# A change to a kernel

A Trainium2 kernel in raw Bass. Each change is traced through the code before it is run; then its result is given, and at the end why.

## The inputs

From the reference program:

~~~python
D_MODEL = 1024
BATCH = 1
SEQ = 256
DEPTH = 2
DEC_BATCH = 8
DEC_SEQ = 1
PAST_LEN = 256
PAGE_SIZE = 128
S5_WIDTH = D_MODEL // 4
S5_GROUP = 16
S5_GROUPS = S5_WIDTH // S5_GROUP
S5_STATE = 64
SB_HEADS = 4
SB_HEAD_DIM = 64
SB_WIDTH = SB_HEADS * SB_HEAD_DIM
SB_BLOCK = 128
SB_BIAS_INIT = -7.0
RET_WIDTH = D_MODEL - S5_WIDTH - SB_WIDTH
RET_HEADS = 4
RET_DV = RET_WIDTH // RET_HEADS
RET_DK = RET_DV // 2
RET_QK = RET_HEADS * RET_DK
RET_CHUNK = 128
ROPE_BASE = 10000.0
D_FF = 2816
CONV_W = 3
LN_EPS = 1e-5
RMS_EPS = 1e-6
ALPHA = (2.0 * DEPTH) ** 0.25
BETA = (8.0 * DEPTH) ** -0.25
SPLITS = [S5_WIDTH, SB_WIDTH, SB_WIDTH, SB_WIDTH, RET_QK, RET_QK, RET_WIDTH, RET_WIDTH]
D_IN = sum(SPLITS)
kernel_name = "hybrid_s5_stickbreak_retention_convffn_step"
F32 = jnp.float32
~~~

The reference program's inputs, by name, type and shape:

~~~text
x_prompt: float32 [1, 256, 1024]
x_sample: float32 [8, 1, 1024]
cache_k: float32 [2, 20, 128, 4, 64]
cache_v: float32 [2, 20, 128, 4, 64]
state_s5_re: float32 [2, 8, 16, 64]
state_s5_im: float32 [2, 8, 16, 64]
state_ret: float32 [2, 8, 4, 64, 128]
state_conv: float32 [2, 8, 2, 5632]
page_table: int32 [8, 2]
ln_in_g: float32 [1024]
ln_in_b: float32 [1024]
w_in: float32 [2, 1024, 2560]
s5_lambda_re: float32 [2, 16, 64]
s5_lambda_im: float32 [2, 16, 64]
s5_log_step: float32 [2, 16]
s5_b_re: float32 [2, 16, 64, 16]
s5_b_im: float32 [2, 16, 64, 16]
s5_c_re: float32 [2, 16, 16, 64]
s5_c_im: float32 [2, 16, 16, 64]
s5_d: float32 [2, 256]
s5_w_glu: float32 [2, 256, 256]
norm_a_g: float32 [2, 256]
norm_b_g: float32 [2, 256]
sb_logit_bias: float32 [2, 4]
ret_gn_g: float32 [2, 512]
ret_gn_b: float32 [2, 512]
w_out: float32 [2, 1024, 1024]
ln1_g: float32 [2, 1024]
ln1_b: float32 [2, 1024]
ffn_w_up: float32 [2, 1024, 5632]
ffn_conv_w: float32 [2, 3, 5632]
ffn_conv_b: float32 [2, 5632]
ffn_w_down: float32 [2, 2816, 1024]
ln2_g: float32 [2, 1024]
ln2_b: float32 [2, 1024]
~~~

## The kernel

This version passes the check below. Parts that the changes do not touch are left out, as marked.

~~~python
import math
from contextlib import ExitStack
import numpy as np
import concourse.bass as bass
from concourse import mybir
F32 = mybir.dt.float32
F32R = mybir.dt.float32r
ALU = mybir.AluOpType
ACT = mybir.ActivationFunctionType
P = 128
SEQ, NS = 256, 8
T = SEQ + NS
DEPTH, D_MODEL, D_FF = 2, 1024, 2816
KT = D_MODEL // P
FT = D_FF // P
HEADS, DH, DV = 4, 64, 128
# ... lines 17 to 19 left out
J = 8
HJ = J // 2
DEC = 384
U, QB_, KB, VB_, QC, KC, VC, GC = 0, 2, 4, 6, 8, 10, 12, 16
N_IN, N_OUT, N_UP = 20, KT, 2 * FT
N_DOWN = KT * FT // 8
UNITS = N_IN + N_OUT + N_UP + N_DOWN
RING = 5
RAW, RAW_UP = 3, 2
RAWS = [RAW, RAW_UP, RAW, RAW_UP]
GB = T + 2
UP = N_IN + N_OUT
SPLIT = [i for i in range(N_IN, UNITS) if not UP <= i < UP + RAW_UP]
SPLITS = len(SPLIT)
SRING = 4
# ... lines 35 to 44 stand in the diff
       "tails": 10, "c1": 11, "glu": 13, "inner": 13, "kt": 13, "values": 14, "sv": 14, "rsq": 14, "vt": 15,
       "rt": 15, "yt": 15, "out": 16, "vb": 17, "gmean": 17, "rms": 17, "gvar": 18}]
PER = {"norm_a_g": 2, "norm_b_g": 2, "gn_g": 4, "gn_b": 4, "ln1_g": 8, "ln1_b": 8, "ln2_g": 8,
# ... lines 48 to 53 left out
N_VEC = 2 * KT + DEPTH * PER_LAYER
CONSTS = ["mean_v", "mean_d", "ident", "tri", "ones", "mask", "mean_w"]
LOG_GAMMA = np.log1p(-np.exp2(-5.0 - np.arange(HEADS)))
TWO_PI = 2.0 * math.pi
TWO_PI_HI = float(np.float32(6.28125))
TWO_PI_LO = TWO_PI - TWO_PI_HI
# ... lines 60 to 62 left out
ROUND_15 = 1.5 * 2.0**8
def hybrid_step(nc, A, O):
    with ExitStack() as ctx:
        sems = {}
        def S(name):
            if name not in sems:
                sems[name] = ctx.enter_context(nc.semaphore(name))
            return sems[name]
        place = {}
        here = [-(-nc.sbuf_base // 64) * 64]
        def at(name, shape, over=None, dt=F32):
            size = int(np.prod(shape[1:])) * 4
            if over is None:
                place[name] = here[0]
                here[0] += -(-size // 32) * 32
            else:
                place[name] = place[over[0]] + 4 * over[1]
            return nc.alloc_sbuf_tensor_at(name, shape, dt, offset=place[name])
# ... lines 81 to 102 left out
        BR, BI, P1, P2, P3, P4 = (work[:, i] for i in range(6))
# ... lines 104 to 106 left out
        turn = at("turn", [P, 2, HJ, T])
        rg = turn[:, 0]
        tabs = [(turn[:, 0, :, 0:SEQ], turn[:, 1, :, 0:SEQ]), None]
        RI = at("RI", [P, HEADS, DEC])
        KD = at("KD", [P, 2, 256])
        VT = at("VT", [P, 2, HEADS * DV])
        VBt = at("VBt", [P, 2, 256])
# ... lines 114 to 128 stand in the diff
        yg = at("yg", [P, 2, T])
        yb = at("yb", [P, 2, T])
        sq2 = at("sq2", [P, 2, T])
# ... lines 132 to 135 left out
        acc = at("acc", [P, 2, T])
        rms2 = at("rms2", [P, 2, T], over=("sqt", 0))
        ysb = at("ysb", [P, 2, 256], over=("sqt", 0))
        sqa = at("sqa", [P, 2, T], over=("acc", 0))
# ... lines 140 to 160 left out
        C = {n: cst[:, i] for i, n in enumerate(CONSTS)}
        ps = ctx.enter_context(nc.psum_tensor("ps", [P, 8, 512], F32))
        def pv(L, name, i=0, n=1):
# ... lines 164 to 174 left out
            def did(self, ins, name=None):
                name = name or self.own
                ins.then_inc(S(name), 1)
                self.n[name] = self.n.get(name, 0) + 1
                self.last = (name, self.n[name])
            def settle(self):
                if self.last:
                    self.eng.wait_ge(S(self.last[0]), self.last[1])
        def need(eng, name, L, k):
# ... lines 184 to 191 stand in the diff
                "vb": 2, "vbev": 2, "rin": 4, "ri": 4, "rstate": 1, "rso": 1, "srg": 1, "sr": 1, "qs": 5,
                "rsq": 1, "otev": 1, "rot": 1, "osamp": 1, "ro": 4, "oev": 4, "gmean": 4, "gd": 4, "gsq": 4,
# ... lines 194 to 203 left out
        def wait_low(eng, L, i):
            mine = [u for u in SPLIT if by_pool(u) == by_pool(i)]
            eng.wait_ge(S("w_lo_pool" if by_pool(i) else "w_lo_dve"), L * len(mine) + mine.index(i) + 1)
# ... lines 207 to 215 left out
        def _(sp):
            sp.dma_start(cst[:, 0:2], A["cst"][:, 0:2]).then_inc(S("ld_means"), 16)
            sp.dma_start(z[:, 0:KT // 2], A["xT"][:, 0:KT // 2]).then_inc(S("ld_xa"), 16)
            sp.dma_start(z[:, KT // 2:], A["xT"][:, KT // 2:]).then_inc(S("ld_xb"), 16)
# ... lines 220 to 226 stand in the diff
                    sp.dma_start(s5in[:], A["s5in"][L]).then_inc(S("ld_s5in"), 16)
                    sp.dma_start(s5b[:], A["s5b"][L]).then_inc(S("ld_s5b"), 16)
                sp.dma_start(s5c[:], A["s5c"][L]).then_inc(S("ld_s5c"), 16)
                sp.dma_start(s5x0[:], A["s5x0"][L]).then_inc(S("ld_x0"), 16)
                sp.dma_start(wglu[:], A["wglu"][L]).then_inc(S("ld_wglu"), 16)
            def unit(L, i):
                n = L * UNITS + i
                if n >= RING:
                    former = n - RING
                    if former % UNITS in SPLIT:
                        wait_low(sp, former // UNITS, former % UNITS)
                    else:
                        sp.wait_ge(S("used"), former + 1)
                sp.dma_start(ring[:, ring_slot(n)], A["units"][n]).then_inc(S(f"ld_w{ring_slot(n)}"), 16)
            def pages(L, what, part=0, parts=1):
                n = NS * PAGES // parts
                for s in range(part * n, (part + 1) * n):
                    idx = sp.value_load(pidx[0:1, s:s + 1], min_val=0, max_val=POOL - 1)
                    src = A[what][L][bass.ds(idx, 1)].rearrange("a p c -> p (a c)")
                    sp.dma_start(kv[:, s // PAGES, s % PAGES], src).then_inc(S("ld_kv"), 16)
            for L in range(DEPTH):
                for i in range(4):
                    unit(L, i)
                    if L == 0 and i == 0:
                        sp.dma_start(s5b[:], A["s5b"][0]).then_inc(S("ld_s5b"), 16)
                        sp.dma_start(vec[:, 2 * KT:], A["vec"][:, 2 * KT:]).then_inc(S("ld_vec"), 16)
                if L == 0:
                    layer_params(0)
                    sp.dma_start(pidx[:], A["pages"]).then_inc(S("ld_pages"), 16)
                    sp.dma_start(cst[:, 2:], A["cst"][:, 2:]).then_inc(S("ld_cst"), 16)
                    sp.dma_start(rope[:], A["rope"]).then_inc(S("ld_tabs"), 16)
                    sp.dma_start(dtab[:], A["dtab"]).then_inc(S("ld_tabs"), 16)
                    sp.dma_start(kdec[:], A["kdec"]).then_inc(S("ld_tabs"), 16)
                    sp.dma_start(gam[:], A["gam"]).then_inc(S("ld_tabs"), 16)
                    sp.wait_ge(S("ld_pages"), 16)
                else:
                    sp.wait_ge(S("used"), UNITS * L)
                    need(sp, "spre", L - 1, 1)
                    sp.wait_ge(S("st_prev"), 16 * L)
                for i in range(4, 13):
# ... lines 267 to 269 left out
                    if i == 8:
                        sp.dma_start(SR[:], A["sret"][L]).then_inc(S("ld_sr"), 16)
                sp.dma_start(prev[:], A["prev"][L]).then_inc(S("ld_prev"), 16)
# ... lines 273 to 279 left out
            for t in (0, KT // 2):
                need(sp, "x", DEPTH, t + KT // 2)
                sp.dma_start(O["y"][:, t:t + KT // 2], x[:, t:t + KT // 2]).then_inc(S("st_y"), 16)
            sp.wait_ge(S("st_y"), 32)
        @block.tensor
        def _(pe):
            E = Engine(pe, "pe_step")
            mm = nc.tensor.matmul
# ... lines 288 to 304 left out
            def split_product(out, i, b, hi, lo, start, stop):
                wh, wl = w_hi[:, split_slot(i), b], w_lo[:, split_slot(i), b]
                mm(out, wh, hi, start=start, stop=False)
                mm(out, wh, lo, start=False, stop=False)
                return mm(out, wl, hi, start=False, stop=stop)
            def ln_shift(q):
                bank = claim(4, "lnd", q, KT)
                E.did(mm(bank[:, 0:T], C["mean_v"], z[:, 0], start=True, stop=True), "lnc")
            def sum_banks(q):
                if q < 2 * DEPTH:
# ... lines 315 to 321 stand in the diff
            def ln_last(q, b1, b2):
                needq(pe, "lnd", q, KT)
                E.did(mm(b1[:, 0:T], C["mean_d"], z[:, KT - 1], start=False, stop=True), "lnmean")
                needq(pe, "lnsq", q, KT)
                E.did(mm(b2[:, 0:T], C["mean_d"], sqt[:, (KT - 1) % 3], start=False, stop=True), "lnvar")
            def ln_sums(q):
                b1, b2 = sum_banks(q)
                ln_most(q, b1, b2)
                ln_last(q, b1, b2)
            def raw_unit(q, i):
                return q // 2 * UNITS + (UP if q % 2 else 0) + i
            def raw_tile(q, i, k, out):
                ins = mm(out[:, 0:GB], ring[:, ring_slot(raw_unit(q, i)), k], zgs[q % 2][:, k], start=(k == 0),
# ... lines 335 to 337 left out
            def raw_first(q):
                out = claim(0, "rawh", q, 1)
                unit_ready(raw_unit(q, 0))
                if q == 0:
                    b1, b2 = sum_banks(q)
# ... lines 343 to 350 stand in the diff
                else:
                    for k in range(KT):
                        if k == 5:
                            b1, b2 = sum_banks(q)
                            ln_most(q, b1, b2)
                            ln_last(q, b1, b2)
                        needq(pe, "zg", q, k + 1)
                        raw_tile(q, 0, k, out)
            def raw_next(q, i):
                out = claim(i, "rawh", q, i + 1)
                unit_ready(raw_unit(q, i))
# ... lines 362 to 383 stand in the diff
                need(pe, "gelu", L, 1)
                pe.wait_ge(S("ld_wglu"), 16 * (L + 1))
                for m in range(2):
                    bank = claim(2 + m, "sig", L, 1)
                    for k in range(2):
                        ins = mm(bank[:, 0:T], wglu[:, k, m * P:(m + 1) * P], yg[:, k],
# ... lines 390 to 405 left out
            def v_samples(L):
                for half in range(2):
                    bank = claim(2 + half, "vbev", L, half + 1)
                    for b in range(4):
                        for h in range(HEADS):
                            v = hb[:, VC + h, SEQ + 4 * half + b:SEQ + 4 * half + b + 1].to_broadcast([P, 32])
                            ins = mm(bank[32 * h:32 * h + 32, b * DV:(b + 1) * DV], v, C["ident"], start=True, stop=True,
                                     tile_position=(0, 32 * h))
# ... lines 414 to 448 left out
            def ret_samples(L):
# ... lines 450 to 455 left out
                for bl in range(2):
                    for half in range(2):
                        for g in range(4):
                            ins = mm(bank[32 * g:32 * g + HEADS, bl * DV:(bl + 1) * DV], qsd[:, half, 2 * g + bl],
                                     SR[:, 2 * g + bl, half], start=(half == 0), stop=(half == 1),
                                     tile_position=(0, 32 * g))
# ... lines 462 to 501 left out
            def sb_sample_scores(L):
                need(pe, "qb", L, 2)
                pe.wait_ge(S("ld_kv"), 16 * NS * PAGES * (2 * L + 1))
# ... lines 505 to 532 left out
            def sb_values(L):
                need(pe, "w", L, 1)
                need(pe, "vbt", L, 1)
                for ht in range(2):
                    bank = claim(6 + ht, "ybev", L, ht + 1)
                    for h in (2 * ht, 2 * ht + 1):
# ... lines 539 to 541 left out
                        mm(o[:, 0:SEQ], VBt[:, 0, 64 * h:64 * h + 64], w0, start=True, stop=False,
                           tile_position=(0, r))
                        ins = mm(o[:, P:SEQ], VBt[:, 1, 64 * h:64 * h + 64], w1, start=False, stop=True,
                                 tile_position=(0, r))
                    E.did(ins, "sby")
            def sb_sample_values(L):
                need(pe, "w", L, 1)
                pe.wait_ge(S("ld_kv"), 16 * NS * PAGES * (2 * L + 2))
# ... lines 550 to 569 left out
            for L in range(DEPTH):
# ... lines 571 to 632 left out
                for k in range(KT):
                    for i in range(3):
                        if k == 0:
                            wait_low(pe, L, N_IN + i)
# ... lines 637 to 640 left out
                for i in range(3, N_OUT):
                    out = claim(OUT_AT[i % 4], "z", L, i + 1)[:, 0:T]
                    wait_low(pe, L, N_IN + i)
# ... lines 644 to 680 left out
        def down_done(eng, L, m):
# ... lines 682 to 684 left out
            else:
                ends = [q for q in range(KT) if ((q + 1) * FT) % 8 != 0]
                eng.wait_ge(S("down"), L * len(ends) + ends.index(m) + 1)
        def branch_done(L, k):
            return [("cata", L, k + 1), ("catb", L, k - 1), ("catc", L, k - 3)][min(k // 2, 2)]
        def bcast(ap, shape, axis):
            return ap.unsqueeze(axis).to_broadcast(shape)
        @block.scalar
        def _(act):
# ... lines 694 to 704 left out
            def logs():
                nc.scalar.preload_act_table_set("natural_log_exp_and_others")
# ... lines 707 to 725 left out
            def ln_scaled(q, gb, between):
                zg = zgs[q % 2]
                E.did(nc.scalar.copy(zg[:, :, T:GB], gb.rearrange("p (c k) -> p k c", c=2)))
                E.settle()
                for t in range(KT):
                    needq(act, "lnd", q, t + 1)
                    E.did(f(zg[:, t, 0:T], z[:, t], ACT.Identity, scale=gb[:, t:t + 1]), "zg")
                    square(q, t)
                    between(t)
                rate(q)
            def ln_in(L):
                q = 2 * L
                correction = corrections(q)
                if L == 0:
                    act.wait_ge(S("ld_vec0"), 16)
                    gb = vec[:, 0:2 * KT]
                else:
                    logs()
# ... lines 744 to 754 stand in the diff
                    E.did(f(x[:, t], z[:, t], ACT.Identity, scale=gb[:, t:t + 1], bias=gb[:, KT + t:KT + t + 1]), "x")
                    if t == 3:
# ... lines 757 to 766 stand in the diff
                gb = pv(L, "ln1_g", 0, 2 * KT)
                logs()
                needq(act, "xn", q - 1, KT)
                act.wait_ge(S("st_kv"), 16 * (L + 1))
                def between(t):
                    if t == 2:
                        split_hi(L, N_IN + 7)
                    if t in (4, 5):
                        split_hi(L, UP + RAW_UP + t - 4)
                ln_scaled(q, gb, between)
                act.wait_ge(S("st_sr"), 16 * (L + 1))
                def upper(t):
                    if t % 2 == 0:
                        need(act, "xe", L, t // 2 + 1)
                    else:
                        act.wait_ge(S("xo"), L * KT // 2 + t // 2 + 1)
                    E.did(nc.scalar.copy(x_hi[:, t], x[:, t]), "x_hi")
                for t in range(1, KT, 2):
                    needq(act, "xn", q, t + 1)
                    E.did(f(x[:, t], z[:, t], ACT.Identity, scale=gb[:, t:t + 1], bias=gb[:, KT + t:KT + t + 1]), "xo")
                    upper(t - 1)
                    upper(t)
                for i in range(RAW_UP):
                    correction(i)
# ... lines 791 to 797 stand in the diff
                f(p[:, jj], steps[:], ACT.Identity, scale=hi)
                f(q[:, jj], steps[:], ACT.Identity, scale=hi, bias=rnd[:])
                E.did(f(low[:, jj], steps[:], ACT.Identity, scale=lo), "turns1")
            def ln_end():
                q = 2 * DEPTH
                logs()
# ... lines 804 to 808 left out
                g, b = pv(DEPTH - 1, "ln2_g", 0, 8), pv(DEPTH - 1, "ln2_b", 0, 8)
# ... lines 810 to 812 left out
            def s5_params(L, part):
                act.wait_ge(S("ld_s5in"), 16 * (L + 1))
                if part == 0:
                    act.wait_ge(S("s5par_v"), 3 * L + 1)
# ... lines 817 to 823 stand in the diff
                    E.did(f(disc[:, 6], disc[:, 7], ACT.Sin, bias=halfpi[:], scale=-1.0), "s5par_a")
            def s5_tables(L, hf):
                need(act, "tph", L, hf + 1)
                TC, TS = tabs[hf]
                if (L, hf) != (1, 0):
                    E.did(f(TC, TS, ACT.Abs))
                    E.settle()
                E.did(f(TS, TS, ACT.Sin, scale=TWO_PI_IN), "tab")
                E.did(f(TC, TC, ACT.Sin, bias=halfpi[:], scale=-TWO_PI_IN), "tab")
            def neg_c(L):
                act.wait_ge(S("ld_s5c"), 16 * (L + 1))
                E.did(nc.scalar.mul(s5c[:, 1], s5c[:, 1], -1.0), "cneg")
# ... lines 836 to 874 left out
            act.dma_start(s5in[:], A["s5in"][0]).then_inc(S("ld_s5in"), 16)
# ... lines 876 to 881 left out
            for L in range(DEPTH):
                at_ = AT[L]
                ln_in(L)
                for i in range(RAW, N_IN):
# ... lines 886 to 888 left out
                    E.did(nc.scalar.copy(hb[:, i], ps[:, in_bank(i), 0:T]), "in_evac")
                    if i == 3:
                        E.settle()
                        needr(act, "rawh", 2 * L, RAW)
                        need(act, "qz0", L, 1)
                        for c in range(2):
                            r = slice(64 * c, 64 * c + 64)
                            E.did(nc.scalar.copy(qz[r, :, c:c + 103:34].rearrange("p g (b h) -> p g b h", b=2),
                                                 hb[r, QB_:QB_ + 2, SEQ:T].rearrange("p h (g b) -> p g b h", b=2)),
                                  "qb")
                    for hf in range(2):
# ... lines 900 to 907 stand in the diff
                                s5_turns_up(L, jj)
                    if i == at_["ss"]:
# ... lines 910 to 913 left out
                    if i == at_["sc"]:
# ... lines 915 to 1014 left out
                for d in range(4, N_DOWN):
                    split_hi(L, UP + N_UP + d)
# ... lines 1017 to 1022 stand in the diff
                        if d == 20:
                            s5_tables(L + 1, 0)
            ln_end()
            for name in ("st_kv", "st_rso", "st_sr"):
                act.wait_ge(S(name), 16 * DEPTH)
        @block.vector
        def _(dve):
            E = Engine(dve, "dve_step")
            tt, ts, stt = nc.vector.tensor_tensor, nc.vector.tensor_scalar, nc.vector.scalar_tensor_tensor
            cp = nc.vector.tensor_copy
# ... lines 1033 to 1039 left out
            def seq(*makers):
                for m in makers:
                    E.settle()
                    E.did(m())
            def ln_diff(q, t):
# ... lines 1045 to 1051 stand in the diff
            def raw_columns(q, i):
                tile_done(dve, q // 2, (UP if q % 2 else 0) + i)
                E.did(cp(gcol[:, i], ps[:, i, T:GB]), "gcol")
# ... lines 1055 to 1058 left out
            def raw_add(q, i):
                needr(dve, "rawv", q, i + 1)
                E.settle()
                E.did(tt(raw_out(q, i), raw_out(q, i), sqt[:, i], ALU.add), "rawh")
# ... lines 1063 to 1147 left out
            def split_lo(L, i):
                need(dve, "w_hi", L, SPLIT.index(i) + 1)
                slot = split_slot(i)
                E.did(tt(w_lo[:, slot], ring[:, ring_slot(L * UNITS + i)], w_hi[:, slot].bitcast(F32), ALU.subtract),
                      "w_lo_dve")
            def gated(L, p):
                need(dve, "fs", L, p + 1)
# ... lines 1155 to 1164 stand in the diff
                seq(lambda: tt(t0, li, dt, ALU.mult))
# ... lines 1166 to 1217 stand in the diff
                q, p = tabs[hf]
                st = bcast(steps[:], [P, HJ, SEQ], 1)
                fh = bcast(fhi[:, hf * HJ:(hf + 1) * HJ], [P, HJ, SEQ], 2)
                fl = bcast(flo[:, hf * HJ:(hf + 1) * HJ], [P, HJ, SEQ], 2)
                if part in (0, None):
                    seq(lambda: tt(p, st, fh, ALU.mult),
                        lambda: ts(q, p, ROUND, -ROUND, ALU.add, ALU.add))
                if part in (1, None):
                    seq(lambda: tt(p, p, q, ALU.subtract),
                        lambda: tt(q, st, fl, ALU.mult))
                if part in (2, None):
                    seq(lambda: tt(p, p, q, ALU.add),
                        lambda: ts(q, p, ROUND, -ROUND, ALU.add, ALU.add))
                if part in (3, None):
                    E.settle()
                    E.did(tt(p, p, q, ALU.subtract), "tph" if L == 0 else None)
                    if L > 0:
                        E.settle()
                        E.did(stt(q, p, -1.0, p, ALU.mult, ALU.max), "tph")
            def s5_turns_down(L):
                q, p = tabs[1]
                need(dve, "turns1", L, HJ)
                E.settle()
                E.did(stt(p, q, -ROUND, p, ALU.add, ALU.subtract))
                seq(lambda: tt(p, low[:], p, ALU.subtract),
# ... lines 1243 to 1249 stand in the diff
                    dve.wait_ge(S("ld_x0"), 16 * (L + 1))
                jr = slice(hf * HJ, (hf + 1) * HJ)
                ar, ai = bcast(are[:, jr], [P, HJ, NS], 2), bcast(aim[:, jr], [P, HJ, NS], 2)
                x0r, x0i = s5x0[:, 0, jr], s5x0[:, 1, jr]
                E.did(tt(stmp[:, 0], ar, x0r, ALU.mult))
                E.did(tt(stmp[:, 1], ai, x0i, ALU.mult))
                E.did(tt(stmp[:, 2], ar, x0i, ALU.mult))
                E.did(tt(stmp[:, 3], ai, x0r, ALU.mult), "dve_x0")
                E.settle()
                E.did(tt(stmp[:, 0], stmp[:, 0], stmp[:, 1], ALU.subtract))
                E.did(tt(stmp[:, 2], stmp[:, 2], stmp[:, 3], ALU.add))
            def s5_pre(L, hf):
                TC, TS = tabs[hf]
                need(dve, "tab", L, 2 * hf + 2)
                need(dve, "buev", L, 2 * hf + 1)
                E.did(tt(P2[:, :, tm], TC, BR[:, :, tm], ALU.mult))
                E.did(tt(P4[:, :, tm], TS, BR[:, :, tm], ALU.mult))
                need(dve, "buev", L, 2 * hf + 2)
                E.settle()
                if hf == 1:
# ... lines 1270 to 1277 stand in the diff
                E.settle()
                for jj in range(HJ):
# ... lines 1280 to 1285 stand in the diff
                E.settle()
                E.did(tt(P2[:, :, tm], TC, BR[:, :, tm], ALU.mult))
                E.did(tt(P1[:, :, tm], TS, BI[:, :, tm], ALU.mult))
                E.did(tt(P4[:, :, tm], TS, BR[:, :, tm], ALU.mult))
                E.did(tt(P3[:, :, tm], TC, BI[:, :, tm], ALU.mult), "s5rd")
                E.settle()
# ... lines 1292 to 1301 stand in the diff
                need(dve, "in_evac", L, KC + 2 - RAW)
                qk = hb[:, QC:QC + 4]
                E.settle()
                E.did(tt(P2[:], qk, bcast(rope[:, 1], [P, 4, T], 1), ALU.mult))
                E.settle()
                E.did(tt(qk, qk, bcast(rope[:, 0], [P, 4, T], 1), ALU.mult))
                E.settle()
                halves, turned = (v.rearrange("p (a s) t -> p a s t", s=2) for v in (qk, P2[:]))
                E.did(tt(halves[:, :, 0], halves[:, :, 0], turned[:, :, 1], ALU.subtract))
                E.did(tt(halves[:, :, 1], halves[:, :, 1], turned[:, :, 0], ALU.add), "qk")
# ... lines 1312 to 1317 left out
            def sample_out(L):
# ... lines 1319 to 1324 left out
                turned = ps[:, 6, 0:2 * P].rearrange("p (b g r) -> p r g b", b=2, g=4)[:, 0:HEADS]
# ... lines 1326 to 1378 left out
            def sb_sample_out(L):
                need(dve, "yst", L, 1)
                turned = ps[:, 3].rearrange("p (b h g r) -> p h g b r", b=2, h=2, g=4)
# ... lines 1382 to 1405 left out
            def s5_skip(L, hf):
                need(dve, "s5y", L, hf + 1)
                E.did(stt(yd[:, hf], hb[:, U + hf], pv(L, "s5_d", hf), ps[:, 2, 0:T], ALU.mult, ALU.add), "yd")
# ... lines 1409 to 1411 left out
            def s5_cat(L):
                need(dve, "rmsr", L, 1)
                for t in range(2):
                    E.did(stt(hb[:, U + t], yg[:, t], pv(L, "norm_a_g", t), rms2[:, 0], ALU.mult, ALU.mult), "cata")
            def residual(L, first, i):
# ... lines 1417 to 1453 stand in the diff
                sb_third(L)
                s5_skip(L, 1)
                rotary(L)
                sb_mask(L)
# ... lines 1458 to 1463 stand in the diff
                gn_center(L)
                ret_states(L, range(NS // 2))
                s5_cat(L)
                sb_cat(L)
                split_lo(L, N_IN + 2)
# ... lines 1469 to 1504 left out
                for i in range(N_UP):
# ... lines 1506 to 1508 left out
                    E.did(cp(cout[:, i], bank[:, SEQ - 2:T]))
                    E.did(stt(c[:, 1:SEQ], bank[:, 0:SEQ - 1], pv(L, "cw1", i), c[:, 1:SEQ], ALU.mult, ALU.add))
                    E.did(tt(c[:, SEQ:T], c[:, SEQ:T], spre[:, i], ALU.add))
                    E.settle()
                    E.did(stt(c[:, 2:SEQ], bank[:, 0:SEQ - 2], pv(L, "cw0", i), c[:, 2:SEQ], ALU.mult, ALU.add),
# ... lines 1514 to 1516 left out
                    if not by_pool(UP + i + 4):
                        split_lo(L, UP + i + 4)
# ... lines 1519 to 1528 stand in the diff
                    while done < KT and (FT * (done + 1) - 1) // 8 == d:
                        i = done
# ... lines 1531 to 1538 left out
                if L + 1 < DEPTH:
# ... lines 1540 to 1542 left out
        def _(pool):
            E = Engine(pool, "pool_step")
            tt = nc.gpsimd.tensor_tensor
            def ln_squares(q):
                for t in range(1, KT - 1):
                    needq(pool, "lnsq", q, t + 1)
                    E.settle()
                    E.did(tt(acc[:, 1], sqt[:, 0] if t == 1 else acc[:, 1], sqt[:, t % 3], ALU.add),
                          "lnacc2" if t == KT - 2 else "pool_ln")
            def split_lo(L, i):
                need(pool, "w_hi", L, SPLIT.index(i) + 1)
                slot = split_slot(i)
                E.did(tt(w_lo[:, slot], ring[:, ring_slot(L * UNITS + i)], w_hi[:, slot].bitcast(F32), ALU.subtract),
                      "w_lo_pool")
            def branch_lo(L, k):
                need(pool, "cat_hi", L, k + 1)
# ... lines 1559 to 1565 stand in the diff
                for k in range(4):
                    branch_lo(L, k)
# ... lines 1568 to 1587 left out
            for name in ("st_s5", "st_prev", "st_conv"):
                pool.wait_ge(S(name), 16 * DEPTH)
# ... lines 1590 to 1607 left out
def lay_out(i):
    f = np.float32
    D = DEPTH
# ... lines 1611 to 1627 left out
    for l in range(D):
# ... lines 1629 to 1631 left out
        cols += [np.broadcast_to(i["sb_logit_bias"][l], (P, HEADS))]
        rows_of = np.zeros((P, 1), f)
        for r in range(P):
            if r % 32 < 8:
                rows_of[r] = i["sb_logit_bias"][l][r % HEADS]
# ... lines 1637 to 1649 stand in the diff
        b = i[nb].reshape(D, 2, HJ, 2, 64, 16)
        cc = i[nc_].reshape(D, J, 2, 16, 64)
        for gl in range(2):
            s5b[:, c, :, gl, :, :, gl] = b[:, :, :, gl].transpose(0, 2, 4, 1, 3)
            s5c[:, c, :, gl, :, gl] = cc[:, :, gl].transpose(0, 1, 3, 2)
    a["s5b"] = s5b.reshape(D, 2, P, 256).transpose(0, 2, 1, 3)
    a["s5c"] = s5c.reshape(D, 2, J, P, 32).transpose(0, 3, 1, 2, 4)
    a["s5x0"] = np.stack([i[n].reshape(D, NS, J, P).transpose(0, 3, 2, 1)
                          for n in ("state_s5_re", "state_s5_im")], 2)
    a["wglu"] = i["s5_w_glu"].reshape(D, 2, P, 256).transpose(0, 2, 1, 3)
    a["kpool"] = i["cache_k"].reshape(D, POOL, PAGE, 2, P).transpose(0, 1, 4, 3, 2).reshape(D, POOL, P, 256)
# ... lines 1661 to 1668 left out
def kernel(**inputs):
# ... lines 1670 to 1679 left out
    D = DEPTH
# ... lines 1681 to 1687 left out
    cp = r["convprev"][:, :, back].transpose(0, 3, 2, 1).reshape(D, NS, 2 * D_FF)
# ... lines 1689 to 1692 left out
~~~

## The check

Each version is built for the chip and then run in the instruction-level simulator with its race detector on. The run must end, and the outputs must be finite and agree with the reference within bounds. A version can fail by a data race, a semaphore race, a deadlock, NaN or inf, wrong values, a read of memory that it has not written, or a refusal by the build. The simulator fills memory that was never written with NaN and refuses most reads of bytes that still belong to an earlier tile. The race detector takes semaphore waits and drains, with what follows from them, as order. Queue order serves between TensorE's matmuls and transposes, except in the row-tile case below; on another engine it does not order a compute instruction's write after an earlier compute instruction's read, whatever the distance. It also counts as data races, when nothing orders them, two engines on one PSUM bank and 32-partition quadrant, reads included; two matmuls from different row tiles of one tiling mode into one bank and quadrant; and two Pool instructions in which different Q7 cores both read or both write the same 16 partitions, the cores being counted from each operand's start partition. A wait on an engine's compute instruction covers its earlier compute instructions. Most reads of SBUF or PSUM bytes last written under another tensor's name are refused, padding included.

## Change 1, to the kernel above

~~~diff
--- before.py
+++ after.py
@@ -35,10 +35,11 @@
 OUT_BANK = [4, 5, 6, 7]
 OUT_AT = [1, 2, 0, 3]
 CSLOTS = 8
-S5_ACT = [5, 6, 8]
-PHASES_AT = [10, 12, 14, 16]
+S5_ACT = [4, 6, 9]
+S5_DVE = [1, 5, 6, 7, 11, 12]
+PHASES_AT = [8, 10, 13, 15]
 TURNS_AT = [[5, 6, 6, 7], [16, 17, 18, 19]]
-AT = [{"b00": 5, "b01": 6, "ss": 6, "sc": 7, "tab": 8, "vbt": 8, "b10": 9, "b11": 10, "c0": 10, "logs": 10, "srg": 12,
+AT = [{"b00": 3, "b01": 4, "ss": 6, "sc": 7, "tab": 8, "vbt": 8, "b10": 9, "b11": 10, "c0": 10, "logs": 10, "srg": 12,
        "tails": 14, "c1": 15, "glu": 16, "inner": 17, "kt": 17, "values": 17, "sv": 17, "rsq": 17, "vt": 16,
        "rt": 18, "yt": 18, "out": 18, "vb": 18, "gmean": 18, "rms": 18, "gvar": 18},
       {"b00": 2, "b01": 3, "ss": 4, "tab": 4, "sc": 5, "b10": 6, "b11": 7, "c0": 7, "logs": 7, "vbt": 8, "srg": 12,
@@ -114,15 +115,19 @@
         tab1 = at("tab1", [P, 2, HJ, SEQ], over=("RI", 0))
         tabs[1] = tab1[:, 0], tab1[:, 1]
         low = at("low", [P, HJ, SEQ], over=("VT", 0))
-        disc = at("disc", [P, 12, 264], over=("RI", 0))
         sqo = RI[:].rearrange("p a b -> p (a b)")[:, 0:HEADS * T].rearrange("p (a b) -> p a b", b=T)
-        s5in = at("s5in", [P, 3, 264])
+        s5in = at("s5in", [P, 3, J])
+        disc = at("disc", [P, 13, J])
         s5b = at("s5b", [P, 2, 256])
-        bb = at("bb", [P, 2, 256])
         s5c = at("s5c", [P, 2, J, 32])
+        cf = at("cf", [P, 2, J, 32])
+        cft = at("cft", [P, 2, J, 32])
         s5x0 = at("s5x0", [P, 2, J, NS])
-        are, aim, mag, fhi, flo = (at(n, [P, J]) for n in ("are", "aim", "mag", "fhi", "flo"))
+        are, aim, fre, fim, mag, fhi, flo = (at(n, [P, J]) for n in ("are", "aim", "fre", "fim", "mag", "fhi", "flo"))
         stmp = at("stmp", [P, 4, HJ, NS])
+        smul = at("smul", [P, 4, HJ, NS])
+        sfin = at("sfin", [P, 2, J])
+        lmul = at("lmul", [P, 4, J])
         s5o = at("s5o", [P, 2, J, NS + 1])
         wglu = at("wglu", [P, 2, 256])
         yd = at("yd", [P, 2, T])
@@ -184,8 +189,8 @@
             eng.wait_ge(S(name), L * PERL[name] + k)
         def in_bank(i):
             return i if i < RAW else (i + 1) % 2
-        PERL = {"in_evac": N_IN - RAW, "x": KT, "xo": KT // 2, "turns1": HJ, "lnacc1": 2,
-                "lnacc2": 2,  "z": 16, "bb": 1, "tph": 2, "tab": 4, "cneg": 1, "bu": 4, "buev": 4,
+        PERL = {"in_evac": N_IN - RAW, "x": KT, "xo": KT // 2, "turns1": HJ, "lnacc1": 3,
+                "lnacc2": 2,  "z": 16, "cf": 1, "s5st": 1, "tph": 2, "tab": 4, "cneg": 1, "bu": 4, "buev": 4,
                 "s5rd": 2, "s5x": 2, "s5y": 2, "yd": 2, "gelu": 1,
                 "glu": 2, "sig": 1, "ya": 1, "sqa": 1, "rms": 2, "rmsl": 1, "rmsr": 1, "cata": 2,
                 "qk": 1, "trk": 1, "kd": 1, "trv": 2, "vt": 2, "trvb": 1, "vbt": 1,
@@ -220,7 +225,7 @@
             def layer_params(L):
                 if L > 0:
                     need(sp, "s5y", L - 1, 2)
-                    need(sp, "bb", L - 1, 1)
+                    need(sp, "cf", L - 1, 1)
                     need(sp, "glu", L - 1, 2)
                     need(sp, "bu", L - 1, 4)
                     sp.wait_ge(S("dve_x0"), L * 2)
@@ -315,7 +320,7 @@
                     return claim(5, "rawh", q, 1), claim(6, "lnv", q, 1)
                 return claim(5, "xn", q, KT), claim(6, "lnv", q, 1)
             def ln_most(q, b1, b2):
-                need(pe, "lnacc1", 0, q)
+                need(pe, "lnacc1", 0, q + 1)
                 mm(b1[:, 0:T], C["mean_d"], acc[:, 0], start=True, stop=False)
                 need(pe, "lnacc2", 0, q)
                 mm(b2[:, 0:T], C["mean_d"], acc[:, 1], start=True, stop=False)
@@ -343,8 +348,11 @@
                     for t in range(KT):
                         needq(pe, "zg", q, t + 1)
                         raw_tile(q, 0, t, out)
-                        E.did(mm(b1[:, 0:T], C["mean_d"], z[:, t], start=(t == 0), stop=(t == KT - 1)),
-                              "lnmean" if t == KT - 1 else None)
+                        if t == KT - 2:
+                            need(pe, "lnacc1", 0, 1)
+                            mm(b1[:, 0:T], C["mean_d"], acc[:, 0], start=True, stop=False)
+                        if t == KT - 1:
+                            E.did(mm(b1[:, 0:T], C["mean_d"], z[:, t], start=False, stop=True), "lnmean")
                         needq(pe, "lnsq", q, t + 1)
                         E.did(mm(b2[:, 0:T], C["mean_d"], sqt[:, t % 3], start=(t == 0), stop=(t == KT - 1)),
                               "lnvar" if t == KT - 1 else "lnsq_pe")
@@ -362,22 +370,27 @@
                 for k in range(KT):
                     raw_tile(q, i, k, out)
             def s5_b(L, hf, c):
-                if hf == 0 and c == 0:
-                    need(pe, "bb", L, 1)
+                pe.wait_ge(S("ld_s5b"), 16 * (L + 1))
                 needr(pe, "rawh", 2 * L, hf + 1)
                 for jj in range(HJ):
                     bank = claim(4 + jj, "buev", L, 2 * hf + c + 1)
-                    ins = mm(bank[:, 0:T], bb[32 * jj:32 * jj + 32, c, hf * P:(hf + 1) * P],
+                    ins = mm(bank[:, 0:T], s5b[32 * jj:32 * jj + 32, c, hf * P:(hf + 1) * P],
                              hb[32 * jj:32 * jj + 32, U + hf], start=True, stop=True)
                 E.did(ins, "bu")
             def s5_c(L, hf):
                 need(pe, "s5x", L, hf + 1)
                 if hf == 0:
+                    need(pe, "cf", L, 1)
                     need(pe, "cneg", L, 1)
                 bank = claim(2, "yd", L, hf + 1)
                 for c, X in enumerate((P1, P3)):
                     for jj in range(HJ):
-                        ins = mm(bank[32 * jj:32 * jj + 32, 0:T], s5c[:, c, hf * HJ + jj], X[:, jj],
+                        mm(bank[32 * jj:32 * jj + 32, 0:SEQ], cf[:, c, hf * HJ + jj], X[:, jj, 0:SEQ],
+                           start=(c == 0), stop=(c == 1), tile_position=(0, 32 * jj))
+                for c in range(2):
+                    for jj in range(HJ):
+                        j = hf * HJ + jj
+                        ins = mm(bank[32 * jj:32 * jj + 32, SEQ:T], s5c[:, c, j], s5o[:, c, j, 1:NS + 1],
                                  start=(c == 0), stop=(c == 1), tile_position=(0, 32 * jj))
                 E.did(ins, "s5y")
             def s5_glu(L):
@@ -744,11 +757,7 @@
                     needq(act, "xn", q - 1, KT)
                     tile_done(act, L - 1, UP + N_UP - 1)
                     gb = pv(L - 1, "ln2_g", 0, 2 * KT)
-                def between(t):
-                    if L == 0 and t == 5:
-                        s5_params(0, 2)
-                        logs()
-                ln_scaled(q, gb, between)
+                ln_scaled(q, gb, lambda t: None)
                 correction(0)
                 for t in range(KT):
                     needq(act, "xn", q, t + 1)
@@ -757,10 +766,10 @@
                         correction(1)
                 if AT[L]["b00"] < RAW:
                     s5_evac(L, 0, 0)
-                    neg_c(L)
                 correction(2)
                 if L == 0:
-                    s5_tables(L, 0)
+                    s5_params(0, 2)
+                    neg_c(0)
             def ln_up(L):
                 q = 2 * L + 1
                 correction = corrections(q)
@@ -791,7 +800,6 @@
             def s5_turns_up(L, jj):
                 if jj == 0:
                     act.wait_ge(S("turned"), L + 1)
-                    need(act, "bb", L, 1)
                 q, p = tabs[1]
                 j = HJ + jj
                 hi, lo = fhi[:, j:j + 1], flo[:, j:j + 1]
@@ -817,7 +825,7 @@
                     E.did(f(disc[:, 0], s5in[:, 2], ACT.Exp), "s5par_a")
                 if part == 1:
                     act.wait_ge(S("s5par_v"), 3 * L + 2)
-                    E.did(f(disc[:, 2], disc[:, 1], ACT.Exp), "s5par_a")
+                    E.did(f(mag[:], disc[:, 1], ACT.Exp), "s5par_a")
                 if part == 2:
                     act.wait_ge(S("s5par_v"), 3 * L + 3)
                     f(disc[:, 5], disc[:, 4], ACT.Sin)
@@ -900,8 +908,8 @@
                         for c in range(2):
                             if i == at_[f"b{hf}{c}"]:
                                 s5_evac(L, hf, c)
-                                if hf == 0 and c == 0:
-                                    neg_c(L)
+                    if L == 0 and i == RAW:
+                        s5_tables(0, 0)
                     if L == 0:
                         for jj in range(HJ):
                             if i == TURNS_AT[0][jj]:
@@ -1017,6 +1025,8 @@
                     if L + 1 < DEPTH:
                         if d in S5_ACT:
                             s5_params(L + 1, S5_ACT.index(d))
+                            if d == S5_ACT[2]:
+                                neg_c(L + 1)
                         for jj in range(HJ):
                             if d == TURNS_AT[1][jj]:
                                 s5_turns_up(L + 1, jj)
@@ -1045,7 +1055,10 @@
                 if q > 0:
                     E.settle()
                 E.did(tt(z[:, t], z[:, t], ps[:, 4, 0:T], ALU.subtract), "lnd")
-                if q > 0 and 0 < t < KT - 1:
+                if q > 0:
+                    ln_add(q, t)
+            def ln_add(q, t):
+                if 0 < t < KT - 1:
                     E.settle()
                     E.did(tt(acc[:, 0], z[:, 0] if t == 1 else acc[:, 0], z[:, t], ALU.add),
                           "lnacc1" if t == KT - 2 else None)
@@ -1155,10 +1168,11 @@
                 c = conv[:, (2 * p + 1) % CSLOTS]
                 E.did(tt(c, conv[:, 2 * p % CSLOTS], c, ALU.mult), "prod")
             lr, li = s5in[:, 0], s5in[:, 1]
-            dt, ldr, mg, n, r, sn, cs, ab, den, t0, t1, t2 = (disc[:, i] for i in range(12))
-            def s5_rates(L):
+            dt, ldr, n, r, ab, sn, cs, den, t0, t1, t2, t3, t4 = (disc[:, i] for i in (0, 1, 2, 3, 4, 5, 6, 8, 9, 10, 11, 12, 7))
+            def s5_limit(L):
                 dve.wait_ge(S("ld_s5in"), 16 * (L + 1))
                 E.did(ts(lr, lr, -1e-4, None, ALU.min), "s5par_v")
+            def s5_rates(L):
                 dve.wait_ge(S("s5par_a"), 3 * L + 1)
                 E.settle()
                 E.did(tt(ldr, lr, dt, ALU.mult), "s5par_v")
@@ -1166,52 +1180,52 @@
             def s5_angle(L):
                 seq(lambda: ts(n, t0, 1.0 / TWO_PI, ROUND, ALU.mult, ALU.add),
                     lambda: ts(n, n, -ROUND, None, ALU.add),
-                    lambda: stt(r, n, -TWO_PI_HI, t0, ALU.mult, ALU.add))
-            def s5_angle2(L):
-                seq(lambda: stt(r, n, -TWO_PI_LO, r, ALU.mult, ALU.add),
+                    lambda: stt(r, n, -TWO_PI_HI, t0, ALU.mult, ALU.add),
+                    lambda: stt(r, n, -TWO_PI_LO, r, ALU.mult, ALU.add),
                     lambda: ts(r, r, PI_SAFE, -PI_SAFE, ALU.min, ALU.max))
                 E.settle()
                 E.did(stt(ab, r, -1.0, r, ALU.mult, ALU.max), "s5par_v")
             def s5_turns(L):
-                seq(lambda: ts(fhi[:], r[:, 0:J], 1.0 / TWO_PI, ROUND_15, ALU.mult, ALU.add),
+                seq(lambda: ts(fhi[:], r, 1.0 / TWO_PI, ROUND_15, ALU.mult, ALU.add),
                     lambda: ts(fhi[:], fhi[:], -ROUND_15, None, ALU.add),
-                    lambda: ts(t1[:, 0:J], r[:, 0:J], 1.0 / TWO_PI, None, ALU.mult))
-                E.settle()
-                E.did(tt(flo[:], t1[:, 0:J], fhi[:], ALU.subtract), "turned")
+                    lambda: ts(t1, r, 1.0 / TWO_PI, None, ALU.mult))
+                E.settle()
+                E.did(tt(flo[:], t1, fhi[:], ALU.subtract), "turned")
             def s5_den(L):
                 seq(lambda: tt(den, lr, lr, ALU.mult),
                     lambda: tt(t1, li, li, ALU.mult),
                     lambda: tt(den, den, t1, ALU.add),
                     lambda: nc.vector.reciprocal(den, den))
-            def s5_a(L):
+            def s5_factor(L):
                 dve.wait_ge(S("s5par_a"), 3 * L + 3)
                 dve.wait_ge(S("s5par_a"), 3 * L + 2)
-                seq(lambda: cp(mag[:], mg[:, 0:J]),
-                    lambda: tt(t0, mg, cs, ALU.mult),
-                    lambda: tt(sn, mg, sn, ALU.mult),
-                    lambda: cp(are[:], t0[:, 0:J]),
-                    lambda: cp(aim[:], sn[:, 0:J]),
-                    lambda: ts(t0, t0, -1.0, None, ALU.add))
-            def s5_f_re(L):
-                seq(lambda: tt(t1, t0, lr, ALU.mult),
-                    lambda: tt(t2, sn, li, ALU.mult),
-                    lambda: tt(t1, t1, t2, ALU.add),
-                    lambda: tt(t1, t1, den, ALU.mult))
-            def s5_f_im(L):
-                seq(lambda: tt(sn, sn, lr, ALU.mult),
-                    lambda: tt(t0, t0, li, ALU.mult),
-                    lambda: tt(t0, sn, t0, ALU.subtract),
-                    lambda: tt(t0, t0, den, ALU.mult))
-            def s5_bb(L):
-                dve.wait_ge(S("ld_s5b"), 16 * (L + 1))
-                fr, fi = t1[:, J:264], t0[:, J:264]
-                seq(lambda: tt(bb[:, 0], fr, s5b[:, 0], ALU.mult),
-                    lambda: tt(t2[:, 0:256], fi, s5b[:, 1], ALU.mult),
-                    lambda: tt(bb[:, 0], bb[:, 0], t2[:, 0:256], ALU.subtract),
-                    lambda: tt(bb[:, 1], fr, s5b[:, 1], ALU.mult),
-                    lambda: tt(t2[:, 0:256], fi, s5b[:, 0], ALU.mult))
-                E.settle()
-                E.did(tt(bb[:, 1], bb[:, 1], t2[:, 0:256], ALU.add), "bb")
+                E.settle()
+                E.did(tt(are[:], mag[:], cs, ALU.mult))
+                E.did(tt(aim[:], mag[:], sn, ALU.mult))
+                E.settle()
+                E.did(ts(t0, are[:], -1.0, None, ALU.add))
+                E.did(tt(t2, aim[:], li, ALU.mult))
+                E.did(tt(t3, aim[:], lr, ALU.mult))
+                E.settle()
+                E.did(tt(t1, t0, lr, ALU.mult))
+                E.did(tt(t4, t0, li, ALU.mult))
+                E.settle()
+                E.did(tt(t1, t1, t2, ALU.add))
+                E.did(tt(t3, t3, t4, ALU.subtract))
+                E.settle()
+                E.did(tt(fre[:], t1, den, ALU.mult))
+                E.did(tt(fim[:], t3, den, ALU.mult))
+            def s5_readout(L):
+                need(dve, "cneg", L, 1)
+                fr, fi = (bcast(v[:], [P, J, 32], 2) for v in (fre, fim))
+                E.settle()
+                E.did(tt(cf[:, 0], s5c[:, 0], fr, ALU.mult))
+                E.did(tt(cft[:, 0], s5c[:, 1], fi, ALU.mult))
+                E.did(tt(cf[:, 1], s5c[:, 1], fr, ALU.mult))
+                E.did(tt(cft[:, 1], s5c[:, 0], fi, ALU.mult))
+                E.settle()
+                E.did(tt(cf[:, 0], cf[:, 0], cft[:, 0], ALU.add))
+                E.did(tt(cf[:, 1], cf[:, 1], cft[:, 1], ALU.subtract), "cf")
             def s5_phases(L, hf, part=None):
                 if L == 0 and hf == 0:
                     dve.wait_ge(S("ld_steps"), 16)
@@ -1243,7 +1257,6 @@
                     lambda: ts(q, p, ROUND, -ROUND, ALU.add, ALU.add))
                 E.settle()
                 E.did(tt(p, p, q, ALU.subtract), "tph")
-            S5_PARTS = (s5_rates, s5_angle, s5_angle2, s5_turns, s5_den, s5_a, s5_f_re, s5_f_im, s5_bb)
             tm = slice(0, SEQ)
             def s5_states(L, hf):
                 if hf == 0:
@@ -1270,8 +1283,6 @@
                     need(dve, "s5y", L, 1)
                 E.did(tt(P1[:, :, tm], TS, BI[:, :, tm], ALU.mult))
                 E.did(tt(P3[:, :, tm], TC, BI[:, :, tm], ALU.mult))
-                E.did(tt(P1[:, :, SEQ:T], stmp[:, 0], BR[:, :, SEQ:T], ALU.add))
-                E.did(tt(P3[:, :, SEQ:T], stmp[:, 2], BI[:, :, SEQ:T], ALU.add))
                 E.settle()
                 E.did(tt(P1[:, :, tm], P2[:, :, tm], P1[:, :, tm], ALU.add))
                 E.did(tt(P3[:, :, tm], P3[:, :, tm], P4[:, :, tm], ALU.subtract))
@@ -1280,6 +1291,30 @@
                     m = mag[:, hf * HJ + jj:hf * HJ + jj + 1].to_broadcast([P, SEQ])
                     E.did(nc.vector.tensor_tensor_scan(BR[:, jj, tm], m, P1[:, jj, tm], 0.0, ALU.mult, ALU.add))
                     E.did(nc.vector.tensor_tensor_scan(BI[:, jj, tm], m, P3[:, jj, tm], 0.0, ALU.mult, ALU.add))
+            def s5_samples(L, hf):
+                jr = slice(hf * HJ, (hf + 1) * HJ)
+                fr, fi = (bcast(v[:, jr], [P, HJ, NS], 2) for v in (fre, fim))
+                br, bi = BR[:, :, SEQ:T], BI[:, :, SEQ:T]
+                if L > 0 and hf == 0:
+                    dve.wait_ge(S("st_s5"), 16 * L)
+                E.did(tt(smul[:, 0], fr, br, ALU.mult))
+                E.did(tt(smul[:, 1], fi, bi, ALU.mult))
+                E.did(tt(smul[:, 2], fr, bi, ALU.mult))
+                E.did(tt(smul[:, 3], fi, br, ALU.mult))
+                E.settle()
+                E.did(tt(smul[:, 0], smul[:, 0], smul[:, 1], ALU.subtract))
+                E.did(tt(smul[:, 2], smul[:, 2], smul[:, 3], ALU.add))
+                E.settle()
+                E.did(tt(s5o[:, 0, jr, 1:NS + 1], stmp[:, 0], smul[:, 0], ALU.add))
+                E.did(tt(s5o[:, 1, jr, 1:NS + 1], stmp[:, 2], smul[:, 2], ALU.add))
+            def s5_finals(L):
+                E.did(tt(lmul[:, 0], fre[:], sfin[:, 0], ALU.mult))
+                E.did(tt(lmul[:, 1], fim[:], sfin[:, 1], ALU.mult))
+                E.did(tt(lmul[:, 2], fre[:], sfin[:, 1], ALU.mult))
+                E.did(tt(lmul[:, 3], fim[:], sfin[:, 0], ALU.mult))
+                E.settle()
+                E.did(tt(s5o[:, 0, :, 0], lmul[:, 0], lmul[:, 1], ALU.subtract))
+                E.did(tt(s5o[:, 1, :, 0], lmul[:, 2], lmul[:, 3], ALU.add), "s5st")
             def s5_post(L, hf):
                 TC, TS = tabs[hf]
                 jr = slice(hf * HJ, (hf + 1) * HJ)
@@ -1292,10 +1327,8 @@
                 E.did(tt(P1[:, :, tm], P2[:, :, tm], P1[:, :, tm], ALU.subtract))
                 E.did(tt(P3[:, :, tm], P3[:, :, tm], P4[:, :, tm], ALU.add))
                 E.settle()
-                if L > 0 and hf == 0:
-                    dve.wait_ge(S("st_s5"), 16 * L)
-                E.did(cp(s5o[:, 0, jr], P1[:, :, SEQ - 1:T]))
-                E.did(cp(s5o[:, 1, jr], P3[:, :, SEQ - 1:T]), "s5x")
+                E.did(cp(sfin[:, 0, jr], P1[:, :, SEQ - 1]))
+                E.did(cp(sfin[:, 1, jr], P3[:, :, SEQ - 1]), "s5x")
             def rotary(L):
                 if L == 0:
                     dve.wait_ge(S("ld_tabs"), 64)
@@ -1417,37 +1450,41 @@
                 bank = ps[:, OUT_AT[i % 4] if first else i % 4, 0:T]
                 tile_done(dve, L, N_IN + i) if first else down_done(dve, L, i)
                 E.did(stt(z[:, i], x[:, i], ALPHA, bank, ALU.mult, ALU.add), "z")
+            S5_PARTS = (s5_limit, lambda L: (s5_rates(L), s5_angle(L)), s5_turns, s5_den, s5_factor, s5_readout)
+            s5_limit(0)
             s5_rates(0)
             needq(dve, "lnc", 0, 1)
             for t in range(KT):
                 if t == KT // 2:
                     dve.wait_ge(S("ld_xb"), 16)
                 ln_diff(0, t)
+            for t in range(KT):
+                ln_add(0, t)
             s5_angle(0)
-            s5_angle2(0)
             s5_turns(0)
             s5_den(0)
-            for part in range(3):
-                s5_phases(0, 0, part)
+            s5_phases(0, 0, 0)
             for L in range(DEPTH):
                 ln_tail_in(L)
                 if L == 0:
+                    s5_phases(0, 0, 1)
+                    raw_add(0, 2)
+                    s5_phases(0, 0, 2)
                     s5_phases(0, 0, 3)
-                    s5_a(0)
-                    s5_f_re(0)
-                    raw_add(0, 2)
-                    s5_f_im(0)
-                    s5_bb(0)
+                    s5_factor(0)
                     s5_states(0, 0)
                 else:
                     s5_states(L, 0)
                     raw_add(2 * L, 2)
                 s5_pre(L, 0)
+                s5_samples(L, 0)
                 if L == 0:
+                    s5_readout(0)
                     s5_turns_down(0)
                 s5_post(L, 0)
                 s5_states(L, 1)
                 s5_pre(L, 1)
+                s5_samples(L, 1)
                 s5_skip(L, 0)
                 sb_second(L)
                 s5_post(L, 1)
@@ -1458,6 +1495,7 @@
                 ret_inner(L)
                 keys_decayed(L)
                 s5_out(L)
+                s5_finals(L)
                 sb_out(L)
                 sample_out(L)
                 sb_sample_out(L)
@@ -1519,10 +1557,10 @@
                 gated(L, FT - 1)
                 done = 0
                 for d in range(N_DOWN):
-                    if d >= 1 and L + 1 < DEPTH:
-                        if d <= len(S5_PARTS):
-                            S5_PARTS[d - 1](L + 1)
-                        elif d in PHASES_AT:
+                    if L + 1 < DEPTH:
+                        if d in S5_DVE:
+                            S5_PARTS[S5_DVE.index(d)](L + 1)
+                        if d in PHASES_AT:
                             s5_phases(L + 1, 0, PHASES_AT.index(d))
                     if 4 <= d + 3 < N_DOWN and not by_pool(UP + N_UP + d + 3):
                         split_lo(L, UP + N_UP + d + 3)
@@ -1559,7 +1597,7 @@
                 E.did(tt(cat_lo[:, k], cat[k], cat_hi[:, k].bitcast(F32), ALU.subtract), "cat_lo_pool")
             E.did(nc.gpsimd.memset(qz[:], 0.0), "qz0")
             for L in range(DEPTH):
-                need(pool, "s5x", L, 2)
+                need(pool, "s5st", L, 1)
                 pool.dma_start(O["s5"][L], s5o[:]).then_inc(S("st_s5"), 16)
                 split_lo(L, N_IN)
                 split_lo(L, N_IN + 1)
@@ -1637,13 +1675,8 @@
         cols += [rows_of]
     a["vec"] = np.concatenate(cols, 1)
     j8 = lambda v: v.reshape(D, J, 2 * 64).transpose(0, 2, 1)
-    def rows(v):
-        v = v.reshape(D, 2, HJ, 1, 1, 2, 64)
-        v = np.broadcast_to(v, (D, 2, HJ, 2, 16, 2, 64))
-        return v.transpose(0, 2, 3, 4, 1, 5, 6).reshape(D, P, 256)
     ls = np.broadcast_to(i["s5_log_step"][:, :, None], i["s5_lambda_re"].shape)
-    a["s5in"] = np.stack([np.concatenate([j8(v), rows(v)], 2)
-                          for v in (i["s5_lambda_re"], i["s5_lambda_im"], ls)], 2)
+    a["s5in"] = np.stack([j8(v) for v in (i["s5_lambda_re"], i["s5_lambda_im"], ls)], 2)
     s5b = np.zeros((D, 2, HJ, 2, 16, 2, 2, 64), f)
     s5c = np.zeros((D, 2, J, 2, 64, 2, 16), f)
     for c, (nb, nc_) in enumerate((("s5_b_re", "s5_c_re"), ("s5_b_im", "s5_c_im"))):
~~~

### Trace

1. The hunks in order.
- Tables: `S5_ACT` [4,6,9], new `S5_DVE`, `PHASES_AT`, and layer 0 `b00`/`b01` become 3/4.
- SBUF: `disc` leaves the alias over `RI` and becomes its own `[P, 13, J]`; `s5in` shrinks; `bb` goes; `cf`, `cft`, `fre`, `fim`, `smul`, `sfin`, `lmul` come.
- `PERL`: `lnacc1` 3, `cf`, `s5st`; `layer_params` waits on `cf`.
- PE: `ln_most` waits `q + 1`; the q=0 mean uses `acc`; `s5_b` reads `s5b`; `s5_c` uses `cf` for the sequence and `s5c` with `s5o` for samples.
- ACT: `ln_in`, `s5_turns_up`; `s5_params` part 1 writes `mag`; `neg_c` and `s5_tables` move.
- DVE: `ln_add`; the `disc` names are remapped; `s5_limit`, `s5_factor`, `s5_readout`, `s5_samples`, `s5_finals`; `s5_pre`, `s5_post` and the schedule change.
- Pool: the `s5o` store waits on `s5st`. Host: `s5in` loses the row part.

2. Space. In bytes per partition: `s5in` 3168 to 96, `disc` +416, `bb` -2048, `cf` and `cft` +4096, `fre` and `fim` +64, `smul` +512, `sfin` +64, `lmul` +128. The net is about +160. Growth is small and the total cannot be formed.

3. `lnacc1`. Does the count match? DVE now runs `ln_add(0, t)`, giving increment 1 at t=6. Then q=1 gives 2, and q=4 gives 5. PE waits `need(pe, "lnacc1", 0, q + 1)`: 2 for q=1, 5 for q=4. With L=0 the PERL value 3 is multiplied by zero. The q=0 loop waits for 1 at t=6, multiplies `acc` (z0 to z6) with `start=True`, then adds z7 at t=7. All eight tiles are counted once. DVE needs only `lnc` and its loads to get there, so there is no cycle. Closed.

4. s5par handshake, layer 0. DVE `s5_limit` makes `s5par_v` 1; ACT part 0 waits for 1 and writes `disc[:, 0]` (dt), giving `s5par_a` 1. DVE `s5_rates` waits for 1, writes `ldr`, `s5par_v` 2. ACT part 1 waits for 2 and writes `mag` from `disc[:, 1]`; ldr is index 1, so it matches. DVE `s5_angle` ends with `ab` and `s5par_v` 3. ACT part 2 waits for 3. Layer 1: limit at d=1, ACT part 0 at 4, rates and angle at 5, ACT parts at 6 and 9, factor at 11. These counts climb without a cycle. The layer 1 write of `mag` waits for `s5par_v` 5, which follows a settle after the layer 0 scans.

5. Do the indices of `disc` still agree between the engines? The old order gave n=3, r=4, sn=5, cs=6, ab=7. The new line pairs `dt, ldr, n, r, ab, sn, cs, den, t0, t1, t2, t3, t4` with `(0, 1, 2, 3, 4, 5, 6, 8, 9, 10, 11, 12, 7)`. So n=2, r=3, ab=4, sn=5, cs=6, and t4=7.
ACT part 2 is unchanged: `f(disc[:, 5], disc[:, 4], ACT.Sin)` and then `E.did(f(disc[:, 6], disc[:, 7], ACT.Sin, bias=halfpi[:], scale=-1.0), "s5par_a")`.
The first was sin(r) and is now sin(ab), with ab = max(-r, r) = |r|. It is finite, but it loses the sign of the angle. The second was sin(pi/2 - ab) and now reads slot 7, which is t4.

6. Who writes slot 7 before that read? The only printed write is `E.did(tt(t4, t0, li, ALU.mult))` in `s5_factor`. That function begins with `dve.wait_ge(S("s5par_a"), 3 * L + 3)`, the increment that the reading ACTIVATE itself makes. In layer 0 the read therefore always precedes the first write. Could another name have filled the bytes? `disc = at("disc", [P, 13, J])` has no `over`, so `at` takes fresh bytes from `here`. No printed tensor is placed over `disc`, and bytes under another name would be refused anyway. ACT parts 0 and 1 write slot 0 and `mag`. The read at `s5_params(0, 2)` in `ln_in(0)` therefore meets 8 unwritten floats in every partition.

7. Does it matter downstream? `cs` enters `are = mag * cs`, then `t0`, `t1`, `fre` and `fim`, then `cf` and the sample states. Were the read let through, NaN fill could reach the S5 outputs. In layer 1 slot 7 holds the old t4, a wrong argument. The Trainium skill's "ScalarE: Activation LUTs" gives out = func(scale * in + bias), with scale -1.0 here, so the operand enters.

8. `s5_c`. Does the second group clear the first in bank 2? On quadrant jj, columns 0:256 finish c=0 and c=1 before the sample group starts on 256:264. The Trainium skill's PSUM page says `first_mm` clears bits, not data, over bank × quadrants. The sequence sums are complete by then, so they survive. All tiles use row position 0 with K=128, so no pair comes from different row tiles.

9. `s5o` samples. The DVE writes precede `s5x`, which PE awaits. Layer 1 writes wait on `st_s5`, and `s5_finals` follows both `s5_skip` calls, which awaited `s5y`. `s5_finals` reads `sfin` from `s5_post(L, 1)`, with settles in `s5_out`'s neighbours partly left out; that point is not decisive.

10. `s5_readout`. `neg_c` sets s5c[1] = -ci. cf0 = cr·fr + (-ci)·fi and cf1 = -ci·fr - cr·fi, which is the intended product with the sign folded in. `stmp` is read in `s5_samples` after the settles in `s5_pre`, and rewritten by `s5_states(L, 1)` after those in `s5_post`. Both close.

11. Weighing. The slot 7 read is certain on every schedule and occurs early, in `ln_in(0)`. The lost sign in sin(|r|) would give wrong values, but later. NaN in outputs would be a consequence of the same read, were it let through. The forecast is a read of memory never written, by the cosine ACTIVATE of `s5_params(0, 2)`.

Verdict before the run: it reads memory that it has not written, or goes out of bounds (chance of passing: 3 in 100).

### Result

The version read memory that it had not written, or went out of bounds.

~~~text
RuntimeError: Attempt to read data for sbuf tensor disc_79 (id: 36) accessed memory that's uninitialized
~~~

## Trying a fix

Steps 5 and 6 found this fault: `disc_79` is `disc`, whose slot 7 the cosine ACTIVATE reads unwritten. ACT still reads r in 4 and ab in 7, so the tuple must place both there; `t4` takes freed slot 3. This also restores the sine's sign.

~~~diff
--- before.py
+++ after.py
@@ -1169,5 +1169,5 @@
                 E.did(tt(c, conv[:, 2 * p % CSLOTS], c, ALU.mult), "prod")
             lr, li = s5in[:, 0], s5in[:, 1]
-            dt, ldr, n, r, ab, sn, cs, den, t0, t1, t2, t3, t4 = (disc[:, i] for i in (0, 1, 2, 3, 4, 5, 6, 8, 9, 10, 11, 12, 7))
+            dt, ldr, n, r, ab, sn, cs, den, t0, t1, t2, t3, t4 = (disc[:, i] for i in (0, 1, 2, 4, 7, 5, 6, 8, 9, 10, 11, 12, 3))
             def s5_limit(L):
                 dve.wait_ge(S("ld_s5in"), 16 * (L + 1))
~~~

`s5_angle` now writes slots 4 and 7 before `s5par_v` reaches 3 * L + 3, the count on which ACT part 2 waits. All thirteen slots stay distinct, and no size or semaphore count changes. Layer 1 rewrites both slots after `s5_factor` of layer 0 awaited ACT's reads. The remaining risk is a fault that the early read hid, in the moved schedule or in left-out lines; the printed handshakes close, so passing is likely. Chance of passing: 87 in 100.

The patched version deadlocked.

~~~text
DeadlockException: Deadlock detected!
simulate(): machine quiescent with 49 timeline(s) still parked — deadlock:
  core 0 I-10233: parked on SemWait { wait: SyncWait { sync_type: semaphore, id: 229, ant_name: Some("w_hi"), wait_mode: sem_ge_imm, wait_value: Some(59), wait_reg: None }, receive_overhead_ns: 35 }
  core 0 I-10235: parked on DeviceAcquire { device: Engine { engine: Pool, component: WAIT_STAGE }, role: OTHER, parts: DeviceParts { mask: 65535, mode: 0 } }
  core 0 I-10237: parked on DeviceAcquire { device: Engine { engine: Pool, component: WAIT_STAGE }, role: OTHER, parts: DeviceParts { mask: 65535, mode: 0 } }
  core 0 I-10239: parked on DeviceAcquire { device: Engine { engine: Pool, component: WAIT_STAGE }, role: OTHER, parts: DeviceParts { mask: 65535, mode: 0 } }
[cut]
~~~

### A second try, on top of the first

The run got past the `disc` read; that fault is gone, and a deadlock it hid now shows. A Pool instruction waits for `w_hi` 59; the list is cut. SPLIT omits units 28 and 29, so 59 is unit 80, down step 8 of layer 0. ACT issues `split_hi` for step 6, then `s5_params(1, 1)`, which waits for `s5par_v` 5. DVE gives that in `s5_rates(1)` at d=5. At d=4 it first runs `split_lo` for step 7, likely DVE's since Pool waits on step 8; that needs `w_hi` 58, which ACT issues only after step 6. `S5_ACT` with 6 against `S5_DVE` with 5 closes the cycle. With `S5_DVE` kept, part 1 must follow ACT's step 7 split. Moving it to 7 suffices, keeps `S5_DVE`, and part 2 stays at 9.

~~~diff
--- before.py
+++ after.py
@@ -36,5 +36,5 @@
 OUT_AT = [1, 2, 0, 3]
 CSLOTS = 8
-S5_ACT = [4, 6, 9]
+S5_ACT = [4, 7, 9]
 S5_DVE = [1, 5, 6, 7, 11, 12]
 PHASES_AT = [8, 10, 13, 15]
~~~

At step 7 ACT has posted `w_hi` 58 before it waits, so DVE can leave d=4 and post `s5par_v` 5 and 6 at d=5. Part 0 at 4 precedes that, and part 2 at 9 precedes `s5_factor` at 11 and `s5_readout` at 12. Part order and counts stay. The risk left is a later fault in layer 1, in the moved phases or in left-out lines; no printed wait shows one. Chance of passing: 85 in 100.

The patched version passed the check.

The runs confirm both cures: the `disc` read is gone, and with part 1 at step 7 the deadlock is too; the patched version was not run on a chip. No wait is added, and only part 1's printed place is given up. Moving `s5_rates` to d=4 looks possible, untried. "the printed handshakes close" was false: the cycle remained. That DVE owns the step 7 split rests on the left-out `by_pool`.

## Why change 1 failed

Two rules decide the case. The check refuses most reads of memory never written, this ACTIVATE's included; before the change, names and literal indices agreed. And waits between in-order streams may close no cycle; before, `s5_rates` ran at d=1, ahead of the splits that now precede it. On a chip, not run, the first fault takes the cosine of whatever the bytes hold and sin(|r|), losing the angle's sign; the second would hang.

The trace in hindsight. The forecast was right for the first fault, and steps 5 and 6 decided it. It missed the second. Step 4 says of the layer 1 schedule "These counts climb without a cycle"; the first try's run contradicts that, since the step compares the `s5par` counts and leaves out the operand splits that ACT and DVE make in the same loop.

One sentence of step 3 is false too: DVE does not need only `lnc` and its loads to reach the first `lnacc1`, because `s5_rates(0)` stands before that loop and waits for `s5par_a` at 1, an increment of ScalarE. Its finding of no cycle there stands, since the patched version keeps that order.

The 160-byte net and the `lnacc1` waits of 2 and 5 recompute. Step 9 leaves the order around `s5_finals` partly to left-out lines and says so. The patched version keeps the printed changes to `s5_c`, `s5o`, `lnacc1` and the readout, so its pass supports the conclusions of steps 8, 9 and 10 in the simulator.

To carry over. When a change renumbers slots of a shared scratch tensor through a tuple of names, list every access on other engines that uses a literal index, and check what each slot holds and who wrote it first. When it also moves handshakes inside loops on two engines, trace every other wait of those loops between the old and new points, to the place of the increment that satisfies it.
